# A change to a kernel

A Trainium2 kernel in Tile. Each change is traced through the code before it is run; then its result is given, and at the end why.

## The inputs

From the reference program:

~~~python
D_MODEL = 2048
BATCH = 1
SEQ = 512
DEPTH = 1
DEC_BATCH = 1
DEC_SEQ = 32
PAST_LEN = 128
CHUNK = 64
MEM_LEN = 256
RET_HEADS = 8
RET_HEAD_DIM = 128
RET_WIDTH = RET_HEADS * RET_HEAD_DIM
GMLP_GROUPS = 4
GMLP_GROUP_DIM = 128
GMLP_WIDTH = GMLP_GROUPS * GMLP_GROUP_DIM
GMLP_CHUNK = 128
XA_HEADS = 4
XA_HEAD_DIM = 128
XA_WIDTH = XA_HEADS * XA_HEAD_DIM
MIX_WIDTH = RET_WIDTH + GMLP_WIDTH + XA_WIDTH
IN_WIDTH = 4 * RET_WIDTH + 3 * GMLP_WIDTH + 2 * XA_WIDTH
ROPE_BASE = 10000.0
EPS = 1e-6
kernel_name = "hybrid_retention_gmlp_memxattn_stream_step"
_first_inputs = setup_inputs
_narrow_inputs = setup_inputs
_drawn_inputs = setup_inputs
def setup_inputs(seed: int = 0) -> dict:
    key = jax.random.key(seed)
    ks = jax.random.split(key, 20)
    f32 = jnp.float32
    nrm = lambda k, shape, scale: jax.random.normal(k, shape, f32) * scale
    return {
        "x_prompt": nrm(ks[0], (BATCH, SEQ, D_MODEL), 1.0),
        "x_sample": nrm(ks[1], (DEC_BATCH, DEC_SEQ, D_MODEL), 1.0),
        "mem_prompt": nrm(ks[2], (BATCH, MEM_LEN, D_MODEL), 1.0),
        "state_ret": nrm(ks[3], (DEPTH, DEC_BATCH, RET_HEADS, RET_HEAD_DIM, RET_HEAD_DIM), 0.5),
        "cache_mem_k": nrm(ks[4], (DEPTH, DEC_BATCH, MEM_LEN, XA_HEADS, XA_HEAD_DIM), 1.0),
        "cache_mem_v": nrm(ks[5], (DEPTH, DEC_BATCH, MEM_LEN, XA_HEADS, XA_HEAD_DIM), 1.0),
        "g_norm": 1.0 + nrm(ks[6], (DEPTH, D_MODEL), 0.02),
        "w_in": nrm(ks[7], (DEPTH, D_MODEL, IN_WIDTH), D_MODEL ** -0.5),
        "g_ret": 1.0 + nrm(ks[8], (DEPTH, RET_WIDTH), 0.02),
        "g_gmlp": 1.0 + nrm(ks[9], (DEPTH, GMLP_WIDTH), 0.02),
        "w_s": nrm(ks[10], (DEPTH, GMLP_GROUPS, GMLP_CHUNK, GMLP_CHUNK), GMLP_CHUNK ** -0.5),
        "b_s": 1.0 + nrm(ks[11], (DEPTH, GMLP_GROUPS, GMLP_CHUNK), 0.02),
        "g_mem": 1.0 + nrm(ks[12], (DEPTH, D_MODEL), 0.02),
        "w_mem_kv": nrm(ks[13], (DEPTH, D_MODEL, 2 * XA_WIDTH), D_MODEL ** -0.5),
        "w_out": nrm(ks[14], (DEPTH, MIX_WIDTH, D_MODEL), MIX_WIDTH ** -0.5),
        "g_final": 1.0 + nrm(ks[15], (D_MODEL,), 0.02),
    }
def setup_inputs(seed=0):
    import zlib
    import numpy as np
    out = dict(_first_inputs(seed))
    spreads = {}
    factors = {}
    for name, (base, spread) in spreads.items():
        noise = np.random.default_rng([zlib.crc32(name.encode()), seed]).standard_normal(out[name].shape)
        drawn = base * np.exp(spread * noise) if base else spread * noise
        out[name] = __import__('jax').numpy.asarray(drawn.astype(out[name].dtype))
    for name, factor in factors.items():
        out[name] = (out[name] * factor).astype(out[name].dtype)
    return out
def setup_inputs(seed=0):
    out = dict(_narrow_inputs(seed))
    wider = {'g_ret': 9.13, 'g_gmlp': 3.22, 'b_s': 11.68, 'g_mem': 3.26, 'g_final': 3.09}
    for name, times in wider.items():
        mean = out[name].mean()
        out[name] = (mean + times * (out[name] - mean)).astype(out[name].dtype)
    return out
def setup_inputs(seed=0):
    import zlib
    import numpy as np
    out = dict(_drawn_inputs(seed))
    spreads = {}
    factors = {}
    for name, (base, spread) in spreads.items():
        noise = np.random.default_rng([zlib.crc32(name.encode()), seed]).standard_normal(out[name].shape)
        drawn = base * np.exp(spread * noise) if base else spread * noise
        out[name] = __import__('jax').numpy.asarray(drawn.astype(out[name].dtype))
    for name, factor in factors.items():
        out[name] = (out[name] * factor).astype(out[name].dtype)
    return out
~~~

## The kernel

This version passes the check below.

~~~python
from contextlib import ExitStack
import concourse.bass as bass
import concourse.tile as tile
from concourse import mybir
from concourse._compat import with_exitstack
F32 = mybir.dt.float32
F32R = mybir.dt.float32r
AF = mybir.ActivationFunctionType
ALU = mybir.AluOpType
AX = mybir.AxisListType
P = 128
D = 2048
KT = 16
TP = 512
TS = 32
T = TP + TS
TH = T // 2
RH = 8
GG = 4
XH = 4
MEM = 256
EPS = 1e-6
DH = 128
C_RQ, C_RK, C_RV, C_RG = 0, 1024, 2048, 3072
C_GU, C_GV, C_GG, C_AQ, C_AG = 4096, 4608, 5120, 5632, 6144
KS = 6
K2 = 2 * KS
KR = KT - K2
GAMMA = [1.0 - 2.0 ** (-5.0 - h) for h in range(RH)]
K_ID, K_TRI, K_COS, K_SIN, K_KA, K_KD, K_KS, K_QD, K_QD2, K_ALL = (
    0, 128, 256, 800, 1344, 1352, 1360, 1368, 1376, 1384)
def constant_table():
    import numpy as np
    f = np.float32
    t = np.zeros((P, K_ALL), f)
    t[:, K_ID:K_ID + P] = np.eye(P, dtype=f)
    j = np.arange(P)
    t[:, K_TRI:K_TRI + P] = (j[:, None] <= j[None, :]).astype(f)
    pos = np.concatenate([np.arange(TP), 128 + np.arange(TS)]).astype(f)
    inv = np.power(f(10000.0), -np.arange(0, DH, 2, dtype=f) / f(DH)).astype(f)
    ang = (pos[None, :] * inv[:, None]).astype(f).astype(np.float64)
    t[:64, K_COS:K_COS + T] = np.cos(ang)
    t[64:, K_COS:K_COS + T] = np.cos(ang)
    t[:64, K_SIN:K_SIN + T] = -np.sin(ang)
    t[64:, K_SIN:K_SIN + T] = np.sin(ang)
    g = np.array(GAMMA, np.float64)[None, :]
    s = DH ** -0.5
    jj = j[:, None].astype(np.float64)
    t[:, K_KA:K_KA + RH] = s * g ** -(jj + 1)
    t[:, K_KD:K_KD + RH] = s * g ** (P - 1 - jj)
    t[:, K_KS:K_KS + RH] = s * g ** (TS - 1 - jj)
    t[:, K_QD:K_QD + RH] = g ** (jj + 1)
    t[:, K_QD2:K_QD2 + RH] = g ** (2 * (jj + 1))
    return t
@with_exitstack
def step_kernel(ctx: ExitStack, tc: tile.TileContext, a, o):
    nc = tc.nc
    xp = a["x_prompt"][0]
    xs = a["x_sample"][0]
    w_in = a["w_in"][0]
    w_out = a["w_out"][0]
    w_kv = a["w_mem_kv"][0]
    def copy(out, in_, scale=1.0):
        nc.scalar.activation(out=out, in_=in_, func=AF.Copy, scale=scale)
    def tt(out, in0, in1, op):
        nc.vector.tensor_tensor(out=out, in0=in0, in1=in1, op=op)
    def stt(out, in0, scalar, in1, op0, op1):
        nc.vector.scalar_tensor_tensor(out=out, in0=in0, scalar=scalar, in1=in1, op0=op0, op1=op1)
    const = ctx.enter_context(tc.tile_pool(name="const", bufs=1))
    wp = ctx.enter_context(tc.tile_pool(name="wp", bufs=3))
    ap = ctx.enter_context(tc.tile_pool(name="ap", bufs=1))
    dp = ctx.enter_context(tc.tile_pool(name="dp", bufs=1, space=bass.MemoryType.DRAM))
    pmm = ctx.enter_context(tc.tile_pool(name="pmm", bufs=2, space=bass.MemoryType.PSUM))
    psm = ctx.enter_context(tc.tile_pool(name="psm", bufs=2, space=bass.MemoryType.PSUM))
    ct = const.tile([P, K_ALL], F32, name="ct")
    gn = const.tile([P, KT], F32, name="gn")
    gm = const.tile([P, KT], F32, name="gm")
    gret = const.tile([P, RH], F32, name="gret")
    mhalf = const.tile([P, 8], F32, name="mhalf")
    ident = ct[:, K_ID:K_ID + P]
    tri = ct[:, K_TRI:K_TRI + P]
    cos = ct[:, K_COS:K_COS + T]
    sin = ct[:, K_SIN:K_SIN + T]
    catd = [dp.tile([P, T], F32, name=f"catd{k}") for k in range(KT)]
    def acc(tag, name):
        return pmm.tile([P, 512], F32, tag=tag, name=name)
    def small(name):
        return psm.tile([P, 1024], F32, tag="sm", name=name)
    def tokens(t):
        return P if t < 4 else TS
    def rsqrt(out, in_, n):
        nc.gpsimd.tensor_tensor(out=out, in0=in_, in1=mhalf[0:n, 0:in_.shape[1]], op=ALU.pow)
    def split(hi, lo, src):
        copy(hi, src)
        tt(lo, src, hi.bitcast(F32), ALU.subtract)
    BLOCKS = ("11", "12", "22", "S1", "S2", "S3", "S4")
    A = {}
    turn = [0]
    def load_weight(src, c0, c1, name):
        parts = []
        for i, (k0, k1) in enumerate(((0, KS), (KS, K2), (K2, KT))):
            r = wp.tile([P, k1 - k0, 2, P], F32, tag="raw" if i < 2 else "rawr", name=f"w{name}_{i}", bufs=3 if i < 2 else 2)
            rows = src[k0 * P:k1 * P, :]
            if c1 == c0 + P:
                nc.sync.dma_start(out=r.rearrange("p k b c -> p k (b c)"),
                                  in_=rows[:, c0:c0 + 2 * P].rearrange("(k p) c -> p k c", p=P))
            else:
                for b, c in enumerate((c0, c1)):
                    nc.sync.dma_start(out=r[:, :, b, :], in_=rows[:, c:c + P].rearrange("(k p) c -> p k c", p=P))
            parts.append(r)
        return parts
    def unit(name, shape=None):
        shape = shape or [P, KS, P]
        return (wp.tile(shape, F32R, tag="whi", name=f"h_{name}"), wp.tile(shape, F32R, tag="wlo", name=f"l_{name}"))
    def rest_unit(r, name):
        hi = wp.tile([P, KR, 2, P], F32R, tag="rhi", name=f"h_{name}", bufs=1)
        lo = wp.tile([P, KR, 2, P], F32R, tag="rlo", name=f"l_{name}", bufs=1)
        split(hi, lo, r)
        return hi, lo
    def passes(w, x):
        return ((w[0], x[0]), (w[0], x[1]), (w[1], x[0]))
    def multiply(ps, w, x, start, stop):
        for k in range(KS):
            for j, (ww, xx) in enumerate(passes(w, x)):
                nc.tensor.matmul(ps[:, 0:TH], lhsT=ww[:, k, :], rhs=xx[:, k, :],
                                 start=start and k == 0 and j == 0, stop=stop and k == KS - 1 and j == 2)
    def multiply_rest(ps, w, b, g, start, stop):
        for k in range(KR):
            for j, (ww, xx) in enumerate(passes(w, A["R"])):
                nc.tensor.matmul(ps[:, 0:TH], lhsT=ww[:, k, b, :], rhs=xx[:, k, g * TH:(g + 1) * TH],
                                 start=start and k == 0 and j == 0, stop=stop and k == KR - 1 and j == 2)
    def project(c0, c1, make, name):
        r1, r2, r3 = load_weight(w_in, c0, c1, name)
        x0, x1 = make(f"{name}_0"), make(f"{name}_1")
        d11, d21, d12, d22 = x0[:, 0:TH], x0[:, TH:T], x1[:, 0:TH], x1[:, TH:T]
        b11, b12, b21, b22 = r1[:, :, 0, :], r1[:, :, 1, :], r2[:, :, 0, :], r2[:, :, 1, :]
        def combine(y, z, n):
            t = wp.tile([P, KS, P], F32, tag="tmp", name=f"{name}{n}", bufs=3)
            tt(t, y, z, ALU.subtract)
            return t
        def ready(src, n):
            u = unit(f"{name}{n}")
            split(u[0], u[1], src)
            return u
        def block(w, b, rest=None):
            turn[0] += 1
            ps = acc("AB"[turn[0] % 2], f"{name}p{turn[0]}")
            multiply(ps, w, A[b], True, rest is None)
            if rest is not None:
                multiply_rest(ps, rr, *rest, False, True)
            return ps[:, 0:TH]
        copy(d11, block(ready(b11, "b11"), "11"))
        t1 = combine(b12, b11, "t1")
        t2 = combine(b22, t1, "t2")
        u2 = wp.tile([P, TH], F32, tag="u2", name=f"{name}u2", bufs=1)
        tt(u2, d11, block(ready(t2, "u2"), "S2"), ALU.add)
        tt(d22, u2, block(ready(combine(b22, b12, "t3"), "u3"), "S3"), ALU.add)
        u = ready(t1, "u1")
        t4 = combine(b21, t2, "t4")
        rr = rest_unit(r3, f"{name}r")
        p5 = block(u, "S1")
        tt(d12, u2, p5, ALU.add)
        tt(d21, d22, block(ready(t4, "u4"), "22", (0, 1)), ALU.add)
        tt(d22, d22, p5, ALU.add)
        tt(d12, d12, block(ready(b22, "b22"), "S4", (1, 0)), ALU.add)
        tt(d11, d11, block(ready(b21, "b21"), "12", (0, 0)), ALU.add)
        turn[0] += 1
        ps = acc("AB"[turn[0] % 2], f"{name}p{turn[0]}")
        multiply_rest(ps, rr, 1, 1, True, True)
        tt(d22, d22, ps[:, 0:TH], ALU.add)
        return x0, x1
    def silu2(x, th):
        nc.scalar.activation(out=th, in_=x, func=AF.Tanh, scale=0.5)
        stt(x, th, 1.0, x, ALU.add, ALU.mult)
    nc.sync.dma_start(out=ct[:, 0:K_COS], in_=a["table"][:, 0:K_COS])
    nc.vector.memset(mhalf, -0.5)
    with nc.allow_non_contiguous_dma(reason="small vectors"):
        nc.scalar.dma_start(out=gm, in_=a["g_mem"][0].rearrange("(k p) -> p k", p=P))
        nc.scalar.dma_start(out=gn, in_=a["g_norm"][0].rearrange("(k p) -> p k", p=P))
        nc.scalar.dma_start(out=gret, in_=a["g_ret"][0].rearrange("(k p) -> p k", p=P))
    with tc.tile_pool(name="mkv", bufs=1) as mkv:
        mkT_p = mkv.tile([P, XH, MEM], F32, name="mkT_p")
        mv_p = mkv.tile([P, 2, 512], F32, name="mv_p")
        with tc.tile_pool(name="pa", bufs=1) as pa:
            tags = ["S2h", "S2l", "S3h", "S3l", "S4h", "S4l"]
            mm_ = [ap.tile([P, 3, 2, MEM], F32R, tag=tags[i], name=f"mm{i}") for i in range(6)]
            mem = [pa.tile([P, D], F32, tag="x", name=f"mem{m}", bufs=2) for m in range(2)]
            def mean_square_rsqrt(x, n, name):
                st = pa.tile([P, 4], F32, tag="xst", name=f"st_{name}", bufs=8)
                junk = ap.tile([P, D], mybir.dt.bfloat16, tag="11h", name=f"junk_{name}")
                nc.scalar.activation(out=junk[0:n], in_=x, func=AF.Square, accum_out=st[0:n, 0:1])
                nc.vector.tensor_scalar(out=st[0:n, 1:2], in0=st[0:n, 0:1], scalar1=1.0 / D, scalar2=EPS,
                                        op0=ALU.mult, op1=ALU.add)
                rsqrt(st[0:n, 2:3], st[0:n, 1:2], n)
                return st[0:n, 2:3]
            def load_mem(q):
                for m in range(2):
                    nc.sync.dma_start(out=mem[m][:, q * 1024:(q + 1) * 1024],
                                      in_=a["mem_prompt"][0, m * P:(m + 1) * P, q * 1024:(q + 1) * 1024])
            def transpose_mem(q):
                for m in range(2):
                    ps = small(f"ps_m{m}_{q}")
                    ms = slice(m * P, (m + 1) * P)
                    for i in range(8):
                        nc.tensor.transpose(ps[:, i * P:(i + 1) * P], mem[m][:, (8 * q + i) * P:(8 * q + i + 1) * P], ident)
                    for i in range(8):
                        k = 8 * q + i
                        hi, lo = mm_[k // 3][:, k % 3, 0, ms], mm_[k // 3][:, k % 3, 1, ms]
                        copy(hi, ps[:, i * P:(i + 1) * P], scale=gm[:, k:k + 1])
                        stt(lo, ps[:, i * P:(i + 1) * P], gm[:, k:k + 1], hi.bitcast(F32), ALU.mult, ALU.subtract)
            def load_x(t):
                n = tokens(t)
                x = pa.tile([P, D], F32, tag="x", name=f"x{t}", bufs=2)
                nc.sync.dma_start(out=x[0:n], in_=xp[t * P:(t + 1) * P, :] if t < 4 else xs)
                return x
            def raw_block(b, tag, pool):
                return pool.tile([P, KS, TH], F32, tag=tag, name=f"raw{b}", bufs=2 if tag == "x" else 1)
            raw = {"11": raw_block("11", "S1h", ap), "21": raw_block("21", "S1l", ap),
                   "12": raw_block("12", "22h", ap), "22": raw_block("22", "r", pa)}
            def norm_x(t, x):
                n = tokens(t)
                r = mean_square_rsqrt(x[0:n], n, f"x{t}")
                nc.vector.tensor_scalar(out=x[0:n], in0=x[0:n], scalar1=r, scalar2=None, op0=ALU.mult)
                first, last = t * P, t * P + n
                for k0, k1 in ((0, KS), (KS, K2), (K2, KT)):
                    ps = small(f"ps_x{t}_{k0}")
                    pv = ps[:, 0:(k1 - k0) * P].rearrange("p (k i) -> p k i", i=P)
                    for k in range(k0, k1):
                        nc.tensor.transpose(pv[:, k - k0, 0:n], x[0:n, k * P:(k + 1) * P], ident[0:n, 0:n])
                    def put(dst, c0, c1):
                        tt(dst, pv[:, :, c0 - first:c1 - first],
                           gn[:, k0:k1].unsqueeze(2).to_broadcast([P, k1 - k0, c1 - c0]), ALU.mult)
                    if k0 == K2:
                        rest = wp.tile([P, KR, P], F32, tag="tmp", name=f"rest{t}", bufs=3)[:, :, 0:n]
                        put(rest, first, last)
                        split(A["R"][0][:, :, first:last], A["R"][1][:, :, first:last], rest)
                        continue
                    for b, c0, c1 in (("11" if k0 == 0 else "12", 0, TH), ("21" if k0 == 0 else "22", TH, T)):
                        e0, e1 = max(c0, first), min(c1, last)
                        if e0 < e1:
                            put(raw[b][:, :, e0 - c0:e1 - c0], e0, e1)
            def kv_units(n):
                r1, r2, r3 = load_weight(w_kv, n * 256, n * 256 + P, f"kv{n}")
                for i, r in enumerate((r1, r2)):
                    for u in range(2):
                        w = unit(f"kv{n}{i}{u}", [P, 3, 256])
                        split(w[0], w[1], r[:, 3 * u:3 * u + 3].rearrange("p k b c -> p k (b c)"))
                        yield KS * i + 3 * u, 3, w
                hi, lo = rest_unit(r3, f"kv{n}r")
                yield K2, KR, (hi.rearrange("p k b c -> p k (b c)"), lo.rearrange("p k b c -> p k (b c)"))
            def multiply_kv(ps, k0, m, w):
                for kk in range(m):
                    k = k0 + kk
                    for m in range(2):
                        ms = slice(m * P, (m + 1) * P)
                        for j, (mi, ww) in enumerate(((0, 0), (0, 1), (1, 0))):
                            nc.tensor.matmul(ps[m][:, 0:256], lhsT=mm_[k // 3][:, k % 3, mi, ms],
                                             rhs=w[ww][:, kk, :], start=(k == 0 and j == 0), stop=(k == KT - 1 and j == 2))
            def keys_to_T(dst, src_sb, name):
                ps = small(f"kT_{name}")
                for h in range(XH):
                    for m in range(2):
                        nc.tensor.transpose(ps[:, h * MEM + m * P:h * MEM + (m + 1) * P],
                                            src_sb[:, m, h * P:(h + 1) * P], ident)
                for h in range(2):
                    copy(dst[:, 2 * h:2 * h + 2, :], ps[:, h * 512:(h + 1) * 512].rearrange("p (h m) -> p h m", h=2))
            def block(b):
                A[b] = [ap.tile([P, KS, TH], F32R, tag=f"{b}{u}", name=f"A{b}{u}") for u in "hl"]
                split(A[b][0], A[b][1], raw[b])
            A["R"] = [ap.tile([P, KR, T], F32R, tag=f"R{u}", name=f"AR{u}") for u in "hl"]
            mk = wp.tile([P, 2, 512], F32, tag="rawr", name="mk", bufs=2)
            load_mem(0)
            rm = None
            for n in range(4):
                ps = [acc(tag, f"kv{tag}{n}") for tag in "AB"]
                for i, (k0, m, w) in enumerate(kv_units(n)):
                    if n == 0 and i == 0:
                        load_mem(1)
                        transpose_mem(0)
                    if n == 0 and i == 2:
                        transpose_mem(1)
                        rm = [mean_square_rsqrt(mem[m], P, f"m{m}") for m in range(2)]
                    multiply_kv(ps, k0, m, w)
                dst = mk if n < 2 else mv_p
                for m in range(2):
                    copy(dst[:, m, (n % 2) * 256:(n % 2 + 1) * 256], ps[m][:, 0:256], scale=rm[m])
                if n == 1:
                    nc.sync.dma_start(out=o["cache_k"][0, 0].rearrange("(m p) h d -> p m (h d)", p=P), in_=mk)
                    keys_to_T(mkT_p, mk, "p")
                if n == 3:
                    nc.sync.dma_start(out=o["cache_v"][0, 0].rearrange("(m p) h d -> p m (h d)", p=P), in_=mv_p)
                norm_x(n, load_x(n))
            norm_x(4, load_x(4))
            block("11")
            block("12")
            raw["S1"] = raw_block("S1", "22l", ap)
            tt(raw["S1"], raw["21"], raw["22"], ALU.add)
            raw["S2"] = raw_block("S2", "x", pa)
            tt(raw["S2"], raw["S1"], raw["11"], ALU.subtract)
            raw["S3"] = raw_block("S3", "x", pa)
            tt(raw["S3"], raw["11"], raw["21"], ALU.subtract)
            block("S2")
            block("S1")
            raw["S4"] = raw_block("S4", "x", pa)
            tt(raw["S4"], raw["12"], raw["S2"], ALU.subtract)
            block("22")
            block("S3")
            block("S4")
            nc.scalar.dma_start(out=ct[:, K_COS:], in_=a["table"][:, K_COS:])
            nc.vector.tensor_scalar(out=gret, in0=gret, scalar1=0.5, scalar2=None, op0=ALU.mult)
        with tc.tile_pool(name="px", bufs=1) as px:
            mkT_s = px.tile([P, XH, MEM], F32, name="mkT_s")
            mv_s = px.tile([P, 2, 512], F32, name="mv_s")
            ck = wp.tile([P, 2, 512], F32, tag="rawr", name="ck", bufs=2)
            nc.sync.dma_start(out=ck, in_=a["cache_mem_k"][0, 0].rearrange("(m p) h d -> p m (h d)", p=P))
            nc.sync.dma_start(out=mv_s, in_=a["cache_mem_v"][0, 0].rearrange("(m p) h d -> p m (h d)", p=P))
            keys_to_T(mkT_s, ck, "s")
            for h in range(XH):
                aq, sg = project(C_AQ + h * P, C_AG + h * P,
                                 lambda name: px.tile([P, T], F32, tag="X", name=f"X{name}", bufs=3), f"xa{h}")
                silu2(sg, px.tile([P, T], F32, tag="th", name=f"xth{h}"))
                pr = px.tile([P, 5, MEM], F32, tag="pr", name=f"pr{h}")
                st = px.tile([P, 3, 5], F32, tag="st", name=f"st{h}", bufs=2)
                for (t0, t1) in ((0, 4), (4, 5)):
                    n = tokens(t0)
                    ps = small(f"sc{h}_{t0}")
                    for t in range(t0, t1):
                        kk = mkT_p if t < 4 else mkT_s
                        nc.tensor.matmul(ps[0:n, (t - t0) * MEM:(t - t0 + 1) * MEM],
                                         lhsT=aq[:, t * P:t * P + n], rhs=kk[:, h, :], start=True, stop=True)
                    nc.vector.tensor_reduce(
                        out=st[0:n, 0, t0:t1],
                        in_=ps[0:n, 0:(t1 - t0) * MEM].rearrange("p (t m) -> p t m", m=MEM),
                        axis=AX.X, op=ALU.max, negate=True)
                    nc.vector.tensor_scalar(out=st[0:n, 0, t0:t1], in0=st[0:n, 0, t0:t1], scalar1=DH ** -0.5,
                                            scalar2=None, op0=ALU.mult)
                    for t in range(t0, t1):
                        nc.scalar.activation(out=pr[0:n, t, :], in_=ps[0:n, (t - t0) * MEM:(t - t0 + 1) * MEM],
                                             func=AF.Exp, bias=st[0:n, 0, t:t + 1], scale=DH ** -0.5,
                                             accum_out=st[0:n, 1, t:t + 1])
                    nc.vector.reciprocal(out=st[0:n, 2, t0:t1], in_=st[0:n, 1, t0:t1])
                    for t in range(t0, t1):
                        nc.vector.tensor_scalar(out=pr[0:n, t, :], in0=pr[0:n, t, :], scalar1=st[0:n, 2, t:t + 1],
                                                scalar2=0.5, op0=ALU.mult, op1=ALU.mult)
                pT = []
                for m in range(2):
                    ps = small(f"pT_ps{h}_{m}")
                    for t in range(5):
                        n = tokens(t)
                        nc.tensor.transpose(ps[:, t * P:t * P + n], pr[0:n, t, m * P:(m + 1) * P], ident[0:n, 0:n])
                    pT.append(px.tile([P, T], F32, tag="pT", name=f"pT{h}{m}", bufs=2))
                    copy(pT[m], ps[:, 0:T])
                ps = small(f"ao{h}")
                hs = slice(h * P, (h + 1) * P)
                for m in range(2):
                    nc.tensor.matmul(ps[:, 0:TP], lhsT=mv_p[:, m, hs], rhs=pT[m][:, 0:TP], start=(m == 0), stop=(m == 1))
                for m in range(2):
                    nc.tensor.matmul(ps[:, TP:T], lhsT=mv_s[:, m, hs], rhs=pT[m][:, TP:T], start=(m == 0), stop=(m == 1))
                tt(sg, ps[:, 0:T], sg, ALU.mult)
                nc.sync.dma_start(out=catd[12 + h], in_=sg)
    with tc.tile_pool(name="pr", bufs=1) as pr_:
        stats = [pr_.tile([P, 5, 8], F32, name=f"stats{i}") for i in range(2)]
        for s_ in stats:
            nc.vector.memset(s_, 1.0)
        def tmp(name):
            return pr_.tile([P, 5, P], F32, tag="tmp", name=name, bufs=3)
        def flat(t):
            return t.rearrange("p t e -> p (t e)")[:, 0:T]
        def rope(x, name):
            sw = flat(tmp(f"sw_{name}"))
            copy(sw[0:64], x[64:128])
            copy(sw[64:128], x[0:64])
            tt(x, x, cos, ALU.mult)
            tt(sw, sw, sin, ALU.mult)
            tt(x, x, sw, ALU.add)
        for h in range(RH):
            gam = GAMMA[h]
            q, k = project(C_RQ + h * P, C_RK + h * P,
                           lambda name: pr_.tile([P, T], F32, tag="qk", name=f"X{name}", bufs=4), f"qk{h}")
            rope(q, f"q{h}")
            rope(k, f"k{h}")
            ps = small(f"s{h}")
            for t in range(5):
                n = tokens(t)
                nc.tensor.matmul(ps[0:n, t * P:t * P + n], lhsT=k[:, t * P:t * P + n], rhs=q[:, t * P:t * P + n],
                                 start=True, stop=True)
            sT = flat(tmp(f"sT{h}"))
            stt(sT[:, 0:TP].rearrange("p (t i) -> p t i", t=4), ps[:, 0:TP].rearrange("p (t i) -> p t i", t=4),
                ct[:, K_KA + h:K_KA + h + 1], tri.unsqueeze(1).to_broadcast([P, 4, P]), ALU.mult, ALU.mult)
            stt(sT[0:TS, TP:T], ps[0:TS, TP:T], ct[0:TS, K_KA + h:K_KA + h + 1], tri[0:TS, 0:TS], ALU.mult, ALU.mult)
            pk = small(f"pk{h}")
            for t in range(5):
                n = tokens(t)
                nc.tensor.transpose(pk[0:n, t * P:(t + 1) * P], k[:, t * P:t * P + n], ident)
            kN = pr_.tile([P, 5, P], F32, tag="kn", name=f"kN{h}")
            copy(kN[:, 0:4, :], pk[:, 0:512].rearrange("p (t e) -> p t e", t=4), scale=ct[:, K_KD + h:K_KD + h + 1])
            copy(kN[0:TS, 4, :], pk[0:TS, 512:640], scale=ct[0:TS, K_KS + h:K_KS + h + 1])
            x, sg = project(C_RV + h * P, C_RG + h * P,
                            lambda name: pr_.tile([P, T], F32, tag="vg", name=f"X{name}", bufs=3), f"vg{h}")
            pv = small(f"pv{h}")
            for t in range(5):
                n = tokens(t)
                nc.tensor.transpose(pv[0:n, t * P:(t + 1) * P], x[:, t * P:t * P + n], ident)
            v = pr_.tile([P, 5, P], F32, tag="v", name=f"vN{h}", bufs=2)
            copy(v[:, 0:4, :], pv[:, 0:512].rearrange("p (t e) -> p t e", t=4))
            copy(v[0:TS, 4, :], pv[0:TS, 512:640])
            silu2(sg, flat(tmp(f"th{h}")))
            pu = small(f"pu{h}")
            for t in range(5):
                n = tokens(t)
                nc.tensor.matmul(pu[:, t * P:(t + 1) * P], lhsT=kN[0:n, t, :], rhs=v[0:n, t, :], start=True, stop=True)
            S = pr_.tile([P, 6, P], F32, tag="S", name=f"S{h}")
            nc.sync.dma_start(out=S[:, 4, :], in_=a["state_ret"][0, 0, h])
            copy(S[:, 0, :], pu[:, 0:P])
            for t in range(1, 4):
                stt(S[:, t, :], S[:, t - 1, :], gam ** P, pu[:, t * P:(t + 1) * P], ALU.mult, ALU.add)
            stt(S[:, 5, :], S[:, 4, :], gam ** TS, pu[:, 512:640], ALU.mult, ALU.add)
            nc.sync.dma_start(out=o["state_p"][0, 0, h], in_=S[:, 3, :])
            nc.sync.dma_start(out=o["state_s"][0, 0, h], in_=S[:, 5, :])
            po = small(f"po{h}")
            for t in range(5):
                n = tokens(t)
                nc.tensor.matmul(po[0:n, t * P:(t + 1) * P], lhsT=sT[0:n, t * P:t * P + n], rhs=v[0:n, t, :],
                                 start=True, stop=(t == 0))
                if t > 0:
                    nc.tensor.matmul(po[0:n, t * P:(t + 1) * P], lhsT=q[:, t * P:t * P + n],
                                     rhs=S[:, t - 1 if t < 4 else 4, :], start=False, stop=True)
            s_ = stats[h % 2]
            bn = pr_.tile([P, 5, 6], F32, tag="bn", name=f"bn{h}", bufs=2)
            for t in range(5):
                n = tokens(t)
                nc.vector.bn_stats(out=bn[0:n, t, :], in_=po[0:n, t * P:(t + 1) * P])
                nc.vector.bn_aggr(out=s_[0:n, t, 0:2], in_=bn[0:n, t, :])
            nc.vector.tensor_scalar(out=s_[:, :, 2], in0=s_[:, :, 1], scalar1=ct[:, K_QD2 + h:K_QD2 + h + 1],
                                    scalar2=EPS, op0=ALU.mult, op1=ALU.add)
            rsqrt(s_[:, :, 3], s_[:, :, 2], P)
            nc.vector.tensor_scalar(out=s_[:, :, 4], in0=s_[:, :, 3], scalar1=ct[:, K_QD + h:K_QD + h + 1],
                                    scalar2=None, op0=ALU.mult)
            on = tmp(f"on{h}")
            for t in range(5):
                n = tokens(t)
                nc.vector.tensor_scalar(out=on[0:n, t, :], in0=po[0:n, t * P:(t + 1) * P], scalar1=s_[0:n, t, 0:1],
                                        scalar2=s_[0:n, t, 4:5], op0=ALU.subtract, op1=ALU.mult)
            pt = small(f"pt{h}")
            for t in range(5):
                n = tokens(t)
                nc.tensor.transpose(pt[:, t * P:t * P + n], on[0:n, t, :], ident[0:n, 0:n])
            stt(sg, pt[:, 0:T], gret[:, h:h + 1], sg, ALU.mult, ALU.mult)
            nc.sync.dma_start(out=catd[h], in_=sg)
    slots = (("11", (0, 1, 2)), ("S2", (3, 4, 5)), ("S1", (6, 7, 12)), ("S3", (13, 14, 15)), ("S4", (8, 9, 10)), ("22", (11,)))
    chi, clo = {}, {}
    with tc.tile_pool(name="pg", bufs=1) as pg:
        gg_bc = pg.tile([P, 512], F32, name="gg_bc")
        bs_bc = pg.tile([P, 512], F32, name="bs_bc")
        wsT = pg.tile([P, GG, P], F32, name="wsT")
        gvN = pg.tile([P, 5, 512], F32, name="gvN")
        ws = pg.tile([P, GG, P], F32, tag="s", name="ws")
        nc.sync.dma_start(out=ws, in_=a["w_s"][0].rearrange("g i j -> i g j"))
        nc.scalar.dma_start(out=gg_bc, in_=a["g_gmlp"].to_broadcast([P, 512]))
        nc.scalar.dma_start(out=bs_bc, in_=a["b_s"][0:1].rearrange("o g i -> o (g i)").to_broadcast([P, 512]))
        ps = small("wsT_ps")
        for g in range(GG):
            nc.tensor.transpose(ps[:, g * P:(g + 1) * P], ws[:, g, :], ident)
        tt(wsT, ps[:, 0:512].rearrange("p (g i) -> p g i", g=GG), tri.unsqueeze(1).to_broadcast([P, GG, P]), ALU.mult)
        def make(name):
            return pg.tile([P, T], F32, tag="X", name=f"X{name}", bufs=5)
        gvT = []
        for u in range(2):
            gvT += project(C_GV + u * 256, C_GV + u * 256 + P, make, f"gv{u}")
        for t in range(5):
            n = tokens(t)
            pv = small(f"gv{t}")
            for g in range(GG):
                nc.tensor.transpose(pv[0:n, g * P:(g + 1) * P], gvT[g][:, t * P:t * P + n], ident)
            bn = pg.tile([P, 12], F32, tag="bn", name=f"gbn{t}", bufs=2)
            nc.vector.bn_stats(out=bn[0:n, 0:6], in_=pv[0:n, 0:512])
            nc.vector.bn_aggr(out=bn[0:n, 6:8], in_=bn[0:n, 0:6])
            nc.vector.tensor_scalar(out=bn[0:n, 8:9], in0=bn[0:n, 7:8], scalar1=EPS, scalar2=None, op0=ALU.add)
            rsqrt(bn[0:n, 9:10], bn[0:n, 8:9], n)
            nc.vector.tensor_scalar(out=gvN[0:n, t, :], in0=pv[0:n, 0:512], scalar1=bn[0:n, 6:7],
                                    scalar2=bn[0:n, 9:10], op0=ALU.subtract, op1=ALU.mult)
            tt(gvN[0:n, t, :], gvN[0:n, t, :], gg_bc[0:n], ALU.mult)
        nc.sync.dma_start(out=o["state_v"][0, 0], in_=gvN[0:TS, 4, :])
        for g in range(GG):
            gu, gate = project(C_GU + g * P, C_GG + g * P, make, f"gg{g}")
            if g == 3:
                for b, ks in slots:
                    hi = ap.tile([P, 3, T], F32R, tag=f"{b}h", name=f"C{b}h")
                    lo = ap.tile([P, 3, T], F32R, tag=f"{b}l", name=f"C{b}l")
                    for i, k in enumerate(ks):
                        chi[k], clo[k] = hi[:, i, :], lo[:, i, :]
                for k in (0, 1, 2, 3, 4, 5, 12, 13, 14, 15, 6, 7, 8, 9, 10):
                    back = wp.tile([P, T], F32, tag="tmp", name=f"back{k}", bufs=3)
                    nc.sync.dma_start(out=back, in_=catd[k])
                    split(chi[k], clo[k], back)
            silu2(gate, pg.tile([P, T], F32, tag="th", name=f"gth{g}"))
            sp = small(f"sp{g}")
            for t in range(5):
                n = tokens(t)
                nc.tensor.matmul(sp[:, t * P:t * P + n], lhsT=gvN[0:n, t, g * P:(g + 1) * P], rhs=wsT[0:n, g, 0:n],
                                 start=True, stop=True)
            s = pg.tile([P, T], F32, tag="s", name=f"s{g}")
            b = bs_bc[:, g * P:(g + 1) * P]
            tt(s[:, 0:TP].rearrange("p (t i) -> p t i", t=4), sp[:, 0:TP].rearrange("p (t i) -> p t i", t=4),
               b.unsqueeze(1).to_broadcast([P, 4, P]), ALU.add)
            tt(s[:, TP:T], sp[:, TP:T], b[:, 0:TS], ALU.add)
            stt(gu, gu, 0.5, s, ALU.mult, ALU.mult)
            tt(gate, gu, gate, ALU.mult)
            if g < 3:
                nc.sync.dma_start(out=catd[8 + g], in_=gate)
            else:
                split(chi[11], clo[11], gate)
    with tc.tile_pool(name="po", bufs=1) as po_:
        gf = ap.tile([P, D], F32, tag="Rl", name="gf")
        zs = ap.tile([TS, D], F32, tag="Rh", name="zs")
        nc.scalar.dma_start(out=gf, in_=a["g_final"].unsqueeze(0).to_broadcast([P, D]))
        zp = po_.tile([P, 4, D], F32, name="zp")
        z = [zp[:, t, :] for t in range(4)] + [zs]
        yTs = ap.tile([P, 3, T], F32, tag="12h", name="yTs")
        ss = [po_.tile([P, 5, 8], F32, name=f"ss{i}") for i in range(2)]
        for s_ in ss:
            nc.vector.memset(s_, 1.0)
        def residual(f, parts, t0, t1):
            yT = yTs[:, turn[0] % 3, :]
            turn[0] += 1
            at = 0
            for ps, w in parts:
                copy(yT[:, at:at + w], ps[:, 0:w])
                at += w
            pt = small(f"yp{f}_{t0}")
            for t in range(t0, t1):
                n = tokens(t)
                b = (t - t0) * P
                nc.tensor.transpose(pt[0:n, b:b + P], yT[:, b:b + n], ident)
            cs = slice(f * P, (f + 1) * P)
            m = min(t1, 4) - t0
            tt(zp[:, t0:t0 + m, cs], pt[:, 0:m * P].rearrange("p (t e) -> p t e", t=m), zp[:, t0:t0 + m, cs], ALU.add)
            if t1 == 5:
                tt(zs[:, cs], pt[0:TS, m * P:(m + 1) * P], zs[:, cs], ALU.add)
        def gather(fp, t0, t1):
            fs = slice(fp * 256, (fp + 1) * 256)
            for t in range(t0, t1):
                n = tokens(t)
                junk = po_.tile([P, 256], mybir.dt.bfloat16, tag="junk", name=f"junk{fp}{t}", bufs=2)
                nc.scalar.activation(out=junk[0:n], in_=z[t][0:n, fs], func=AF.Square,
                                     accum_out=ss[t // 2 > 0][0:n, t, fp:fp + 1])
            m = min(t1, 4)
            tt(zp[:, t0:m, fs], zp[:, t0:m, fs], gf[:, fs].unsqueeze(1).to_broadcast([P, m - t0, 256]), ALU.mult)
            if t1 == 5:
                tt(zs[:, fs], zs[:, fs], gf[0:TS, fs], ALU.mult)
        def finish(i, t0, t1):
            fin = po_.tile([P, 3, 5], F32, name=f"fin{i}")
            u = slice(t0, t1)
            nc.vector.tensor_reduce(out=fin[:, 0, u], in_=ss[i][:, u, :], axis=AX.X, op=ALU.add)
            nc.vector.tensor_scalar(out=fin[:, 1, u], in0=fin[:, 0, u], scalar1=1.0 / D, scalar2=EPS,
                                    op0=ALU.mult, op1=ALU.add)
            rsqrt(fin[:, 2, u], fin[:, 1, u], P)
            for t in range(t0, t1):
                n = tokens(t)
                if t % 2 == 0:
                    nc.vector.tensor_scalar(out=z[t][0:n], in0=z[t][0:n], scalar1=fin[0:n, 2, t:t + 1], scalar2=None,
                                            op0=ALU.mult)
                else:
                    copy(z[t][0:n], z[t][0:n], scale=fin[0:n, 2, t:t + 1])
                dst = o["y_p"][0, t * P:(t + 1) * P, :] if t < 4 else o["y_s"][0]
                nc.sync.dma_start(out=dst, in_=z[t][0:n])
        def column_units(r, c, rr, name):
            out = []
            for i in range(2):
                w = unit(f"{name}{i}")
                split(w[0], w[1], r[i][:, :, c, :])
                out.append(w)
            return ([(k, out[0][0][:, k, :], out[0][1][:, k, :]) for k in range(KS)]
                    + [(k, rr[0][:, k - K2, c, :], rr[1][:, k - K2, c, :]) for k in range(K2, KT)]
                    + [(k, out[1][0][:, k - KS, :], out[1][1][:, k - KS, :]) for k in range(KS, K2)])
        def product(parts, units):
            for i, (k, hi, lo) in enumerate(units):
                for j, (ww, xx) in enumerate(((hi, chi), (hi, clo), (lo, chi))):
                    for ps, c0, c1 in parts:
                        nc.tensor.matmul(ps[:, 0:c1 - c0], lhsT=ww, rhs=xx[k][:, c0:c1],
                                         start=(i == 0 and j == 0), stop=(i == KT - 1 and j == 2))
        for fp in range(8):
            fs = slice(fp * 256, (fp + 1) * 256)
            r = load_weight(w_out, fp * 256, fp * 256 + P, f"o{fp}")
            nc.sync.dma_start(out=zp[:, :, fs], in_=xp[:, fs].rearrange("(t p) c -> p t c", p=P))
            nc.sync.dma_start(out=zs[:, fs], in_=xs[:, fs])
            rr = rest_unit(r[2], f"o{fp}r")
            if fp < 7:
                for c in range(2):
                    f = 2 * fp + c
                    ps = [acc(tag, f"op{tag}{f}") for tag in "AB"]
                    product([(ps[0], 0, TH), (ps[1], TH, T)], column_units(r, c, rr, f"o{f}"))
                    residual(f, [(ps[0], TH), (ps[1], TH)], 0, 5)
                gather(fp, 0, 5)
            else:
                units = [column_units(r, c, rr, f"o{2 * fp + c}") for c in range(2)]
                for g, (t0, t1) in enumerate(((0, 2), (2, 5))):
                    for c in range(2):
                        f = 2 * fp + c
                        ps = acc("AB"[g], f"op{g}{f}")
                        c0, c1 = t0 * P, min(t1 * P, T)
                        product([(ps, c0, c1)], units[c])
                        residual(f, [(ps, c1 - c0)], t0, t1)
                    gather(fp, t0, t1)
                    finish(g, t0, t1)
_INS = ["x_prompt", "x_sample", "mem_prompt", "state_ret", "cache_mem_k", "cache_mem_v", "g_norm", "w_in", "g_ret",
        "g_gmlp", "w_s", "b_s", "g_mem", "w_mem_kv", "w_out", "g_final"]
_OUTS = [("y_p", (1, 512, 2048)), ("y_s", (1, 32, 2048)), ("state_p", (1, 1, 8, 128, 128)),
         ("cache_k", (1, 1, 256, 4, 128)), ("cache_v", (1, 1, 256, 4, 128)),
         ("state_s", (1, 1, 8, 128, 128)), ("state_v", (1, 1, 32, 512))]
def kernel(**inputs):
    import numpy as np
    import concourse.bacc as bacc
    from concourse.bass_utils import run_bass_kernel_spmd
    nc = bacc.Bacc("TRN2", target_bir_lowering=False, num_devices=1)
    arrays, a, o = {}, {}, {}
    for name in _INS + ["table"]:
        v = constant_table() if name == "table" else np.ascontiguousarray(inputs[name])
        arrays[f"in_{name}"] = v
        a[name] = nc.dram_tensor(f"in_{name}", v.shape, mybir.dt.from_np(v.dtype), kind="ExternalInput").ap()
    for name, shape in _OUTS:
        o[name] = nc.dram_tensor(f"out_{name}", shape, F32, kind="ExternalOutput").ap()
    with tile.TileContext(nc) as tc:
        step_kernel(tc, a, o)
    r = run_bass_kernel_spmd(nc, [arrays], core_ids=[0])
    return tuple(r.results[0][f"out_{name}"] for name, _ in _OUTS)
~~~

## The check

Each version is built for the chip and then run in the instruction-level simulator with its race detector on. The run must end, and the outputs must be finite and agree with the reference within bounds. A version can fail by a data race, a semaphore race, a deadlock, NaN or inf, wrong values, a read of memory that it has not written, or a refusal by the build. The simulator fills memory that was never written with NaN and refuses most reads of bytes that still belong to an earlier tile. Tile gives a tile its slot at its first write; tiles of one tag take their slots in the order in which the code first writes them, while other ready work may be reordered; a deadlock over slots is found when the kernel is built.

## Change 1, to the kernel above

~~~diff
--- before.py
+++ after.py
@@ -129,7 +129,7 @@
             for j, (ww, xx) in enumerate(passes(w, A["R"])):
                 nc.tensor.matmul(ps[:, 0:TH], lhsT=ww[:, k, b, :], rhs=xx[:, k, g * TH:(g + 1) * TH],
                                  start=start and k == 0 and j == 0, stop=stop and k == KR - 1 and j == 2)
-    def project(c0, c1, make, name):
+    def project(c0, c1, make, name, other=iter(())):
         r1, r2, r3 = load_weight(w_in, c0, c1, name)
         x0, x1 = make(f"{name}_0"), make(f"{name}_1")
         d11, d21, d12, d22 = x0[:, 0:TH], x0[:, TH:T], x1[:, 0:TH], x1[:, TH:T]
@@ -153,21 +153,35 @@
         t1 = combine(b12, b11, "t1")
         t2 = combine(b22, t1, "t2")
         u2 = wp.tile([P, TH], F32, tag="u2", name=f"{name}u2", bufs=1)
-        tt(u2, d11, block(ready(t2, "u2"), "S2"), ALU.add)
-        tt(d22, u2, block(ready(combine(b22, b12, "t3"), "u3"), "S3"), ALU.add)
+        u = ready(t2, "u2")
+        next(other, None)
+        tt(u2, d11, block(u, "S2"), ALU.add)
+        u = ready(combine(b22, b12, "t3"), "u3")
+        next(other, None)
+        tt(d22, u2, block(u, "S3"), ALU.add)
         u = ready(t1, "u1")
         t4 = combine(b21, t2, "t4")
         rr = rest_unit(r3, f"{name}r")
+        next(other, None)
         p5 = block(u, "S1")
         tt(d12, u2, p5, ALU.add)
-        tt(d21, d22, block(ready(t4, "u4"), "22", (0, 1)), ALU.add)
+        u = ready(t4, "u4")
+        next(other, None)
+        tt(d21, d22, block(u, "22", (0, 1)), ALU.add)
         tt(d22, d22, p5, ALU.add)
-        tt(d12, d12, block(ready(b22, "b22"), "S4", (1, 0)), ALU.add)
-        tt(d11, d11, block(ready(b21, "b21"), "12", (0, 0)), ALU.add)
+        u = ready(b22, "b22")
+        next(other, None)
+        tt(d12, d12, block(u, "S4", (1, 0)), ALU.add)
+        u = ready(b21, "b21")
+        next(other, None)
+        tt(d11, d11, block(u, "12", (0, 0)), ALU.add)
+        next(other, None)
         turn[0] += 1
         ps = acc("AB"[turn[0] % 2], f"{name}p{turn[0]}")
         multiply_rest(ps, rr, 1, 1, True, True)
         tt(d22, d22, ps[:, 0:TH], ALU.add)
+        for _ in other:
+            pass
         return x0, x1
     def silu2(x, th):
         nc.scalar.activation(out=th, in_=x, func=AF.Tanh, scale=0.5)
@@ -315,10 +329,9 @@
             nc.sync.dma_start(out=ck, in_=a["cache_mem_k"][0, 0].rearrange("(m p) h d -> p m (h d)", p=P))
             nc.sync.dma_start(out=mv_s, in_=a["cache_mem_v"][0, 0].rearrange("(m p) h d -> p m (h d)", p=P))
             keys_to_T(mkT_s, ck, "s")
-            for h in range(XH):
-                aq, sg = project(C_AQ + h * P, C_AG + h * P,
-                                 lambda name: px.tile([P, T], F32, tag="X", name=f"X{name}", bufs=3), f"xa{h}")
+            def attend(h, aq, sg):
                 silu2(sg, px.tile([P, T], F32, tag="th", name=f"xth{h}"))
+                yield
                 pr = px.tile([P, 5, MEM], F32, tag="pr", name=f"pr{h}")
                 st = px.tile([P, 3, 5], F32, tag="st", name=f"st{h}", bufs=2)
                 for (t0, t1) in ((0, 4), (4, 5)):
@@ -342,14 +355,17 @@
                     for t in range(t0, t1):
                         nc.vector.tensor_scalar(out=pr[0:n, t, :], in0=pr[0:n, t, :], scalar1=st[0:n, 2, t:t + 1],
                                                 scalar2=0.5, op0=ALU.mult, op1=ALU.mult)
+                yield
+                yield
                 pT = []
                 for m in range(2):
                     ps = small(f"pT_ps{h}_{m}")
                     for t in range(5):
                         n = tokens(t)
                         nc.tensor.transpose(ps[:, t * P:t * P + n], pr[0:n, t, m * P:(m + 1) * P], ident[0:n, 0:n])
-                    pT.append(px.tile([P, T], F32, tag="pT", name=f"pT{h}{m}", bufs=2))
+                    pT.append(px.tile([P, T], F32, tag="pT", name=f"pT{h}{m}", bufs=1))
                     copy(pT[m], ps[:, 0:T])
+                yield
                 ps = small(f"ao{h}")
                 hs = slice(h * P, (h + 1) * P)
                 for m in range(2):
@@ -358,6 +374,13 @@
                     nc.tensor.matmul(ps[:, TP:T], lhsT=mv_s[:, m, hs], rhs=pT[m][:, TP:T], start=(m == 0), stop=(m == 1))
                 tt(sg, ps[:, 0:T], sg, ALU.mult)
                 nc.sync.dma_start(out=catd[12 + h], in_=sg)
+            other = iter(())
+            for h in range(XH):
+                aq, sg = project(C_AQ + h * P, C_AG + h * P,
+                                 lambda name: px.tile([P, T], F32, tag="X", name=f"X{name}", bufs=4), f"xa{h}", other)
+                other = attend(h, aq, sg)
+            for _ in other:
+                pass
     with tc.tile_pool(name="pr", bufs=1) as pr_:
         stats = [pr_.tile([P, 5, 8], F32, name=f"stats{i}") for i in range(2)]
         for s_ in stats:
@@ -373,12 +396,13 @@
             tt(x, x, cos, ALU.mult)
             tt(sw, sw, sin, ALU.mult)
             tt(x, x, sw, ALU.add)
-        for h in range(RH):
-            gam = GAMMA[h]
-            q, k = project(C_RQ + h * P, C_RK + h * P,
-                           lambda name: pr_.tile([P, T], F32, tag="qk", name=f"X{name}", bufs=4), f"qk{h}")
+        kept = {}
+        def scores(h, q, k):
             rope(q, f"q{h}")
             rope(k, f"k{h}")
+            yield
+            yield
+            yield
             ps = small(f"s{h}")
             for t in range(5):
                 n = tokens(t)
@@ -388,6 +412,7 @@
             stt(sT[:, 0:TP].rearrange("p (t i) -> p t i", t=4), ps[:, 0:TP].rearrange("p (t i) -> p t i", t=4),
                 ct[:, K_KA + h:K_KA + h + 1], tri.unsqueeze(1).to_broadcast([P, 4, P]), ALU.mult, ALU.mult)
             stt(sT[0:TS, TP:T], ps[0:TS, TP:T], ct[0:TS, K_KA + h:K_KA + h + 1], tri[0:TS, 0:TS], ALU.mult, ALU.mult)
+            yield
             pk = small(f"pk{h}")
             for t in range(5):
                 n = tokens(t)
@@ -395,8 +420,12 @@
             kN = pr_.tile([P, 5, P], F32, tag="kn", name=f"kN{h}")
             copy(kN[:, 0:4, :], pk[:, 0:512].rearrange("p (t e) -> p t e", t=4), scale=ct[:, K_KD + h:K_KD + h + 1])
             copy(kN[0:TS, 4, :], pk[0:TS, 512:640], scale=ct[0:TS, K_KS + h:K_KS + h + 1])
-            x, sg = project(C_RV + h * P, C_RG + h * P,
-                            lambda name: pr_.tile([P, T], F32, tag="vg", name=f"X{name}", bufs=3), f"vg{h}")
+            kept[h] = (q, sT, kN)
+        def retain(h, x, sg):
+            q, sT, kN = kept.pop(h)
+            gam = GAMMA[h]
+            silu2(sg, flat(tmp(f"th{h}")))
+            yield
             pv = small(f"pv{h}")
             for t in range(5):
                 n = tokens(t)
@@ -404,7 +433,7 @@
             v = pr_.tile([P, 5, P], F32, tag="v", name=f"vN{h}", bufs=2)
             copy(v[:, 0:4, :], pv[:, 0:512].rearrange("p (t e) -> p t e", t=4))
             copy(v[0:TS, 4, :], pv[0:TS, 512:640])
-            silu2(sg, flat(tmp(f"th{h}")))
+            yield
             pu = small(f"pu{h}")
             for t in range(5):
                 n = tokens(t)
@@ -417,6 +446,8 @@
             stt(S[:, 5, :], S[:, 4, :], gam ** TS, pu[:, 512:640], ALU.mult, ALU.add)
             nc.sync.dma_start(out=o["state_p"][0, 0, h], in_=S[:, 3, :])
             nc.sync.dma_start(out=o["state_s"][0, 0, h], in_=S[:, 5, :])
+            yield
+            yield
             po = small(f"po{h}")
             for t in range(5):
                 n = tokens(t)
@@ -441,12 +472,23 @@
                 n = tokens(t)
                 nc.vector.tensor_scalar(out=on[0:n, t, :], in0=po[0:n, t * P:(t + 1) * P], scalar1=s_[0:n, t, 0:1],
                                         scalar2=s_[0:n, t, 4:5], op0=ALU.subtract, op1=ALU.mult)
+            yield
+            yield
             pt = small(f"pt{h}")
             for t in range(5):
                 n = tokens(t)
                 nc.tensor.transpose(pt[:, t * P:t * P + n], on[0:n, t, :], ident[0:n, 0:n])
             stt(sg, pt[:, 0:T], gret[:, h:h + 1], sg, ALU.mult, ALU.mult)
             nc.sync.dma_start(out=catd[h], in_=sg)
+        other = iter(())
+        for h in range(RH):
+            q, k = project(C_RQ + h * P, C_RK + h * P,
+                           lambda name: pr_.tile([P, T], F32, tag="qk", name=f"X{name}", bufs=4), f"qk{h}", other)
+            x, sg = project(C_RV + h * P, C_RG + h * P,
+                            lambda name: pr_.tile([P, T], F32, tag="vg", name=f"X{name}", bufs=3), f"vg{h}", scores(h, q, k))
+            other = retain(h, x, sg)
+        for _ in other:
+            pass
     slots = (("11", (0, 1, 2)), ("S2", (3, 4, 5)), ("S1", (6, 7, 12)), ("S3", (13, 14, 15)), ("S4", (8, 9, 10)), ("22", (11,)))
     chi, clo = {}, {}
     with tc.tile_pool(name="pg", bufs=1) as pg:
~~~

### Trace

1. The diff by hunk.
   - `project` gains `other=iter(())`. It is advanced by seven `next(other, None)` calls, each after a `ready(...)` or `rest_unit`, or just before the last `acc`, and drained by `for _ in other` at the end. Tags whi, wlo, tmp, u2, rhi, rlo, A and B keep their counts.
   - The cross-attention body becomes generator `attend(h, aq, sg)`. Tag X goes from 3 to 4 slots and pT from 2 to 1. Head h is emitted inside `project` of head h+1, and the last head after the loop.
   - The retention body splits into `scores` (emitted inside the vg project) and `retain` (emitted inside the next qk project). `q, sT, kN` pass through `kept`, and `silu2(sg, flat(tmp(f"th{h}")))` moves ahead of `pv`.

2. `project`: does splitting `tt(u2, d11, block(ready(t2,"u2"),"S2"))` alter the arithmetic? `u = ready(t2, "u2")` then `block(u, "S2")` keeps the operands. The u1, t4, rr order is unchanged, and `block(u, "S1")` follows with u still from t1, because the third `next` assigns nothing in this scope. Then `u` is t4, b22 and b21 in turn. First writes of whi keep the order b11, t2, t3, t1, t4, b22, b21. `rr` is bound before `"22", (0, 1)` reads it by closure. All seven products are unchanged.

3. Generator counting. `scores`: next 1 gives the two ropes, 2 and 3 nothing, 4 `s{h}` and `sT`, 5 `pk`, `kN` and `kept[h]`, then exhausted, and `next(other, None)` absorbs that. `retain`: 1 th, 2 pv/v, 3 pu/S, 4 nothing, 5 po/stats/on, 6 nothing, 7 pt and the store. `attend`: 1 silu2, 2 scores and softmax, 3 nothing, 4 pT, 5 ao and the store. Is `kept.pop(h)` reached before `kept[h]` is set? The vg project drains `scores(h)` before returning, and `retain(h)` first runs in the next project or the trailing loop. No KeyError arises. Every generator is drained inside its pool's `with`.

4. Names and values at the delayed bodies. `attend` takes h, aq and sg as arguments, so loop rebinding does not touch them; `gam` and `s_` are local to `retain`. `aq` and `sg` are complete, since `project` writes all four quadrants before it returns. `rope` runs on finished q and k, and `sT` and `kN` come after it in the emitted code. No read precedes its writer.

5. X with 4 slots. Head 0 takes slots 0 and 1. Head 1's `copy(d11, ...)` takes 2 while aq0 and sg0 still live, and its `tt(d22, ...)` takes 3. Head 2's d11 needs aq0's slot: aq0 is last read by the score matmuls emitted at next 2 of head 1's project. Head 2's d22 needs sg0, last read by its store to `catd[12]`, also emitted earlier. Head 3 repeats this with aq1 and sg1. No waiting cycle.

6. pT with one slot. `copy(pT[0], ...)` takes it; `copy(pT[1], ...)` is a second tile of the same tag and must wait until every reader of pT[0] ends. In code order the readers are: prompt m=0 (pT[0]), prompt m=1 (pT[1]), sample m=0 (pT[0]), sample m=1 (pT[1]). In strict code order, prompt m=1 waits for pT[1], whose copy waits for sample m=0, standing behind prompt m=1: a cycle. Is that order forced?

7. `ps[:, 0:TP]` is 512 fp32, exactly 2048 bytes, the first bank of `ao`; `ps[:, TP:T]` is the first 32 columns of the second bank. The sample m=0 matmul shares neither bytes nor bank with prompt m=1, and needs only pT[0], mv_s and the `ao` slot. So it is ready work that may be placed ahead. Its `start=True` clears flags in the second bank only, which is how the Trainium skill's PSUM page describes the zero region, so bringing it forward harms no open sum.

8. Can `ao` get its PSUM slot then? Tag sm has two: `pT_ps{h}_0` and `pT_ps{h}_1`. The first is freed by `copy(pT[0])`; the second is held until `copy(pT[1])`. `ao` is the next sm tile and takes the first slot. Both m=0 matmuls then run, pT[0] is released, pT[1] is copied, and both m=1 matmuls follow. The next head's pT[0] waits only for the previous pT[1]'s matmuls.

9. Does the scheduler really place PE work past a stalled matmul? The printed tail tests it. At fp == 7, `units = [column_units(...) for c in range(2)]` first writes four whi tiles with `bufs=3`. The fourth needs the first released; the first is read by the g=0, c=0 product and again by the g=1, c=0 product, which stands in code after g=0, c=1, a reader of the fourth. Strict order would lock there too, and this kernel builds and passes. So ready PE work does move past a product waiting on a slot; the pT case has the same shape and needs only one independent matmul moved.

10. Retention tags. qk, 4 slots: q and k of h plus those of h+1; q_h's last reads are the po matmuls inside project qk{h+1}, and q_{h+2} comes later. vg, 3 slots: x_h is last read by `pv`; `sg_h` is stored by the end of project qk{h+1}, before vg{h+1}. Four tiles of two heads therefore cycle through three slots without a later reader being needed.

11. Retention tmp, 3 slots, order of first writes: sw_q, sw_k, sT, th, on, then sw_q of h+1. th takes sw_q's slot and on takes sw_k's, while sT lives until po. By sw_q of h+1, th's last read and sT's last read (at po) both stand earlier in code. kn with one slot: `kN{h}` is last read by pu in `retain(h)`, before `kN{h+1}`. S passes on its one slot, and v, bn and the two stats alternate, as their readers finish. These close.

12. sm order in retention is s, pk, pv, pu, po, pt. Each is evacuated by code emitted before the tile two places later. `project` itself uses only A and B, two one-bank slots each, beside two two-bank sm slots: 8 banks. No new bank is shared. The race question for silu2 moved ahead of `pv` closes because it touches only sg and th, while `pv` reads x.

13. Space and operands. px gains one X of 544·4 = 2176 bytes and loses one pT of 2176 bytes: net zero. The retention pool's counts are unchanged. No instruction changes engine, dtype or operand; partial-row reads such as `pr[0:n]` and `on[0:n]` keep their bounds.

14. Forecast. The riskiest new access is `copy(pT[1], ...)` into pT's single slot. It closes through `ps[:, TP:T]` lying in its own bank, which leaves sample m=0 free to go first, with the four-into-three whi tiles at fp == 7 as evidence that the scheduler makes such moves. If that reordering did not happen, a slot deadlock at build would be the first failure. Everything else closes by slot counts and generator drains, so a pass is expected.

Verdict before the run: it passes the check (chance of passing: 83 in 100).

### Result

The version deadlocked.

~~~text
DeadlockException: Deadlock detected!
Tile gf_8478 (needed by I-8480, InstDMACopy from kernel.py::558) is waiting for a slot of tag 'Rl' of pool 'ap' (bufs=1); all of that tag's slots are held by ARl_119.
Tile zs_8479 (needed by I-8494, InstDMACopy from kernel.py::628) is waiting for a slot of tag 'Rh' of pool 'ap' (bufs=1); all of that tag's slots are held by ARh_118.
Tile pT01_1386 (needed by I-1387, InstActivation from kernel.py::64) is waiting for a slot of tag 'pT' of pool 'px' (bufs=1); all of that tag's slots are held by pT00_1378.
Tile h_xa3r_1932 (needed by I-1934, InstActivation from kernel.py::64) is waiting for a slot of tag 'rhi' of pool 'wp' (bufs=1); all of that tag's slots are held by h_xa2r_1638.
Tile wvg0_2_2411 (needed by I-2412, InstDMACopy from kernel.py::109) is waiting for a slot of tag 'rawr' of pool 'wp' (bufs=2); all of that tag's slots are held by wqk0_2_2168, wxa3_2_1814.
Tile sc1_0_1589 (needed by I-1590, InstMatmult from kernel.py::342) is waiting for a slot of tag 'sm' of pool 'psm' (bufs=2); all of that tag's slots are held by ao0_1425, pT_ps0_1_1380.
Tile Xxa2_1_1524 (needed by I-1631, InstTensorTensor from kernel.py::66) is waiting for a slot of tag 'X' of pool 'px' (bufs=4); all of that tag's slots are held by Xxa0_1_987, Xxa1_0_1229, Xxa1_1_1230, Xxa2_0_1523.
Tile xa3t4_1930 (needed by I-1931, InstTensorTensor from kernel.py::66) is waiting for a slot of tag 'tmp' of pool 'wp' (bufs=3); all of that tag's slots are held by xa3t1_1843, xa3t2_1845, xa3t3_1875.
Tile wvg0_0_2405 (needed by I-2406, InstDMACopy from kernel.py::109) is waiting for a slot of tag 'raw' of pool 'wp' (bufs=3); all of that tag's slots are held by wqk0_0_2162, wqk0_1_2165, wxa3_1_1811.
Tile h_xa3u3_1877 (needed by I-1879, InstActivation from kernel.py::64) is waiting for a slot of tag 'whi' of pool 'wp' (bufs=3); all of that tag's slots are held by h_xa2b21_1758, h_xa3b11_1819, h_xa3u2_1848.
[cut]
~~~

## Trying a fix

Step 6 found the cycle: `pT01_1386` waits for the slot held by `pT00_1378`, whose last reader stands behind prompt m=1; `ao0_1425` already holds its `sm` slot. A repair must emit both m=0 matmuls before `copy(pT[1], ...)`. A second slot would overrun px's tight budget.

~~~diff
--- before.py
+++ after.py
@@ -358,5 +358,6 @@
                 yield
                 yield
-                pT = []
+                ao = small(f"ao{h}")
+                hs = slice(h * P, (h + 1) * P)
                 for m in range(2):
                     ps = small(f"pT_ps{h}_{m}")
@@ -364,14 +365,10 @@
                         n = tokens(t)
                         nc.tensor.transpose(ps[:, t * P:t * P + n], pr[0:n, t, m * P:(m + 1) * P], ident[0:n, 0:n])
-                    pT.append(px.tile([P, T], F32, tag="pT", name=f"pT{h}{m}", bufs=1))
-                    copy(pT[m], ps[:, 0:T])
-                yield
-                ps = small(f"ao{h}")
-                hs = slice(h * P, (h + 1) * P)
-                for m in range(2):
-                    nc.tensor.matmul(ps[:, 0:TP], lhsT=mv_p[:, m, hs], rhs=pT[m][:, 0:TP], start=(m == 0), stop=(m == 1))
-                for m in range(2):
-                    nc.tensor.matmul(ps[:, TP:T], lhsT=mv_s[:, m, hs], rhs=pT[m][:, TP:T], start=(m == 0), stop=(m == 1))
-                tt(sg, ps[:, 0:T], sg, ALU.mult)
+                    pT = px.tile([P, T], F32, tag="pT", name=f"pT{h}{m}", bufs=1)
+                    copy(pT, ps[:, 0:T])
+                    yield
+                    nc.tensor.matmul(ao[:, 0:TP], lhsT=mv_p[:, m, hs], rhs=pT[:, 0:TP], start=(m == 0), stop=(m == 1))
+                    nc.tensor.matmul(ao[:, TP:T], lhsT=mv_s[:, m, hs], rhs=pT[:, TP:T], start=(m == 0), stop=(m == 1))
+                tt(sg, ao[:, 0:T], sg, ALU.mult)
                 nc.sync.dma_start(out=catd[12 + h], in_=sg)
             other = iter(())
~~~

Each pT tile now has both its readers before the next pT copy, so one slot suffices. The `sm` order becomes pT_ps0, ao, pT_ps1: ao keeps one slot while the other turns over. The two open sums lie in separate banks. `attend` now ends on the sixth of seven `next` calls, and no space is added. The remaining risk is a fault in the retention half that the first deadlock hid; its slot counts close in code order. Chance of passing: 88 in 100.

The patched version passed the check.

The run confirms that the fourfold use of `ao` no longer locks and that the retention half passes in this version, which was not run on a chip. The patch cures the fault and keeps `bufs=1`. Holding both halves at once was already given up by change 1 with `bufs=1`; the patch adds only that `ao` spans a yield. "A repair must emit both m=0 matmuls" is too strong: `pT[1]` could take tag `th`, idle by then. The budget claim was not run.

## Why change 1 failed

The deciding rule is that Tile frees a slot only after the last access to the tile in it. The passing kernel had `bufs=2` for `pT`, so both halves could live until the last `ao` matmul, whatever order the four took.

With one slot the sample m=0 matmul had to pass prompt m=1. That it was held back because both write one tile is likely; the message does not name that pair.

On a chip. The build stops while the instructions are being ordered, so no program exists and nothing reaches a chip.

The trace in hindsight. Step 6 found the cycle; steps 7 to 9 closed it wrongly. Step 7 called the sample m=0 matmul "ready work that may be placed ahead" because `ps[:, TP:T]` lies in another bank. Disjoint banks were taken as enough for Tile to reorder two matmuls of one tile, which no printed line promises. Step 8 built its sequence on that, and the result contradicts it.

Step 9's count is right: four `whi` tiles meet `bufs=3` at fp == 7, and g=1, c=0 must pass g=0, c=1. But those products write different PSUM tiles, tags A and B, while all four `ao` matmuls write one tile. "The pT case has the same shape" does not follow.

Step 14 carried the same closure into the forecast, although the alternative it named, a slot deadlock at build, is what came. The patched version needs no such move, because its code order already frees the slot.

To carry over. When a change cuts a tag's slots, list every reader of the older tile: if one follows in code a reader of the next tile of that tag, and both readers write the same tile, do not count on the scheduler to swap them. Evidence of reordering between different PSUM tiles does not carry over to one tile.
